# A change to a kernel

A Trainium2 kernel in raw Bass. Each change is traced through the code before it is run; then its result is given, and at the end why.

## The inputs

From the reference program:

~~~python
D_MODEL = 1024
BATCH = 1
SEQ = 256
DEPTH = 2
GRID_W = 64
CTX_LEN = 256
EPS = 1e-6
POOL_WINDOWS = (2, 4, 8, 16)
POOL_GROUPS = 4
POOL_GROUP_DIM = D_MODEL // 16
POOL_WIDTH = POOL_GROUPS * POOL_GROUP_DIM
SGU_CHUNK = 128
SGU_HEADS = 4
SGU_HEAD_DIM = D_MODEL // 16
SGU_WIDTH = SGU_HEADS * SGU_HEAD_DIM
NA_HEAD_DIM = 64
NA_HEADS = D_MODEL // 128
NA_WIDTH = NA_HEADS * NA_HEAD_DIM
NA_KH = 8
NA_KW = 16
ROPE_THETA = 10000.0
N_BRANCH = 3
D_FF = 4 * D_MODEL
P_END = POOL_WIDTH
U_END = P_END + SGU_WIDTH
VS_END = U_END + SGU_WIDTH
Q_END = VS_END + NA_WIDTH
K_END = Q_END + NA_WIDTH
V_END = K_END + NA_WIDTH
PROJ_COLS = V_END + N_BRANCH * D_MODEL
SPLIT_POINTS = (P_END, U_END, VS_END, Q_END, K_END, V_END)
N_MIXERS = 3
D_FF_2 = 4 * D_MODEL
NORM_EPS = 1e-6
ROPE_BASE = 10000.0
A_HEADS = 8
A_DQK = D_MODEL // (2 * A_HEADS)
A_DV = D_MODEL // A_HEADS
A_CHUNK = 128
A_IN = 2 * A_HEADS * A_DQK + A_HEADS * A_DV + D_MODEL + 4 * A_HEADS
SWA_HEADS = 16
def setup_inputs(seed=0):
    out = dict(first_inputs(seed))
    for name, value in second_inputs(seed + 1).items():
        if name != "x":
            out[name + "_2"] = value
    return out
def setup_inputs(seed=0):
    import zlib
    import numpy as np
    out = dict(_drawn_inputs(seed))
    spreads = {}
    factors = {'na_rpb': 7.042,
     'norm_mix_2': 6.592,
     'norm_ffn_2': 4.599,
     'mlstm_head_norm_2': 8.0,
     'swa_sink_2': 8.0,
     'final_norm_2': 2.797}
    for name, (base, spread) in spreads.items():
        noise = np.random.default_rng([zlib.crc32(name.encode()), seed]).standard_normal(out[name].shape)
        drawn = base * np.exp(spread * noise) if base else spread * noise
        out[name] = jnp.asarray(drawn.astype(out[name].dtype))
    for name, factor in factors.items():
        out[name] = (out[name] * factor).astype(out[name].dtype)
    return out
~~~

## The kernel

This version passes the check below. Parts that the changes do not touch are left out, as marked.

~~~python
from contextlib import ExitStack
import numpy as np
import concourse.bass as bass
from concourse import mybir
F32 = mybir.dt.float32
F32R = mybir.dt.float32r
ALU = mybir.AluOpType
ACT = mybir.ActivationFunctionType
AX_X = mybir.AxisListType.X
P = 128
D = 1024
KC = D // P
LAT = 256
CTX = 256
ALL = LAT + CTX
# ... lines 16 to 19 left out
HD = 64
QSCALE = HD ** -0.5
RPB_H, RPB_W = 15, 31
LN_EXP = "natural_log_exp_and_others"
# ... lines 24 to 29 stand in the diff
V_COND = 0
V_BMOD = V_COND + 2 * KC * 2
V_N1 = V_BMOD + 4 * 48
# ... lines 33 to 36 left out
V_GB = V_HN + MH
# ... lines 38 to 43 left out
def make_plan():
    phases = []
    hunits = []
    bank_of, nth = [], []
# ... lines 48 to 57 left out
    def phase(kind, tiles=(), units=0, mods=(), per=1, twice=(), at=None, splits=0, extra=None, banks=(0, 1, 2, 3), halves=(), spread=False, **kw):
        ph = dict(kind=kind, norm=n["norm"], head=n["head"], x=n["x"], s=n["s"], u=n["u"], mu=n["mu"], **kw)
        mods = list(mods)
        steps, rest = [], None
        for i, e in enumerate(tiles):
            st = dict(i=i, s=n["s"] if e is not None else None, u=n["u"], units=e or 0, mods=[], modu=None, modkey=None, parts=[], late=False,
                      half=i in halves, extra=(extra or {}).get(i, ()))
            n["s"] += e is not None
            add_units((e or 0) + len(st["extra"]), banks)
            if at is None or i in at:
                count = 2 if i in twice else per
                st["mods"], mods = mods[:count], mods[count:]
            st["parts"] = [(key, range(2 if spread else 4)) for key in st["mods"]]
            if rest is not None:
                st["parts"].append((rest, range(2, 4)))
            rest = st["mods"][-1] if spread and st["mods"] else None
            full = [key for key, ks in st["parts"] if key[2] and ks[-1] == 3]
            assert len(full) < 2 or kind == "mod0"
            if full:
                st["modu"], st["modkey"] = n["mu"], full[0]
                n["mu"] += 1
            steps.append(st)
        assert not mods and rest is None
        add_units(units, banks)
        n["x"] += splits
        ph.update(steps=steps, end=n["u"])
        if kind == "to_h":
# ... lines 85 to 90 stand in the diff
            n["sq"] += ph["squares"] != "first"
            n["sq7"] += ph["squares"] != "first"
        phases.append(ph)
        return ph
    def blocks(layer, first, last):
        return [(layer, b, half) for b in range(first, last) for half in range(2)]
# ... lines 97 to 101 left out
    for layer in range(4):
        block, l = layer // 2, layer % 2
        cols = ALL if l == 0 else LAT
        nt = cols // P
        base = dict(layer=layer, block=block, l=l, cols=cols)
# ... lines 107 to 109 left out
        n["norm"] += 1
        if block == 0:
            phase("b1_in", tiles=(nt, 2, nt, 2, 2, 2, 2, 4, 4), extra=small,
                  mods=blocks(0, 4, 8) if l == 0 else (), at=range(1, 9), **base)
            if layer == 1:
                phase("load_ctx", block=1)
# ... lines 116 to 125 stand in the diff
            phase("to_h", tiles=(2,) * 4, src="m", gate=2, name="m_out", **base)
        else:
            turns = lambda *cs: tuple(("rope", c) for c in cs)
            phase("s_in", tiles=(2, 2, 2, 4, 2), extra={2: turns(0, 1), 3: turns(8, 9), 4: turns(2, 3)}, **base)
            phase("s_heads", tiles=(2,), extra={0: turns(4, 5, 6, 7)}, banks=(0,), **base)
            n["head"] += 8
            k = n["turn"] % 4
# ... lines 133 to 150 stand in the diff
def build(nc, io):
    plan, bank_of, nth = make_plan()
    ctx = ExitStack()
    with ctx:
        def sb(name, shape, dtype=F32):
            return ctx.enter_context(nc.sbuf_tensor(name, shape, dtype))
        def sem(name):
            return ctx.enter_context(nc.semaphore(name))
        ring = sb("ring", [P, SLOTS, TILE])
        w_h = sb("w_h", [P, 2, TILE], F32R)
        w_l = sb("w_l", [P, 2, TILE], F32R)
        h = sb("h", [P, KC, ALL])
        with nc.sbuf_tensor("hid", [P, 32, 512], F32) as hid:
# ... lines 164 to 170 stand in the diff
        windows = sb("windows", [P, MH, RPB_WIN])
        with nc.sbuf_tensor("x0_h", [P, 4, 512], F32R) as x0_h, nc.sbuf_tensor("x0_l", [P, 4, 512], F32R) as x0_l:
            pass
        mask_r = x0_l[:, 3, :].rearrange("p (q n) -> p q n", q=2)
        ident_r = x0_l[:, 2, LAT:LAT + P]
        work = sb("work", [P, 6, 1024])
        scr = work[:, 1:3, :].rearrange("p b (q n) -> p b q n", q=2)
        pt = work[:, 0:4:3, :].rearrange("p b (q k n) -> p b q k n", q=2, k=4)
        aux = sb("aux", [P, A_SIZE])
        ident = sb("ident", [P, P])
        unit = sb("unit", [P, 5])
        final_w = sb("final_w", [P, KC])
        mean_d = unit[:, 1:2].broadcast_to([P, P])
# ... lines 184 to 186 left out
        mod = sb("mod", [P, 2, 48, 2])
        gain = sb("gain", [P, 2, 2, KC, 2])
# ... lines 189 to 206 left out
        PS = ctx.enter_context(nc.psum_tensor("PS", [P, 8, 512], F32))
# ... lines 208 to 213 left out
        gate = big[:, 12:16, :]
# ... lines 215 to 239 left out
        ssum = pt[:, 0, 0, :, :].rearrange("p b n -> p (b n)")
        nrm = scr[:, 1, :, :]
        weighted = (sqb[:, 0, 0:LAT], sqb[:, 1, 0:LAT], nrm[:, 1, 0:LAT])
        rs = pt[:, 1, 0, :, :].rearrange("p b n -> p (b n)")
# ... lines 244 to 249 left out
        s_mcol = sem("mod_columns_ready")
# ... lines 251 to 265 left out
        s_unit = sem("unit_done")
        s_free = [sem(f"bank_evacuated_{i}") for i in range(4)]
        s_silu = sem("silu_ready")
        s_silu_a = sem("silu_sigmoid")
        s_sq = sem("square_sum_ready")
        s_sqm = sem("mean_square_done")
        s_rstd = sem("inverse_deviation_ready")
        s_sq7 = sem("last_square_ready")
# ... lines 274 to 278 left out
        s_fsum = sem("final_squares_summed")
        s_fmean = sem("final_mean_square_done")
# ... lines 281 to 286 stand in the diff
        s_ff = sem("hidden_ready")
        s_bias = sem("bias_ready")
# ... lines 289 to 336 left out
        def view8(t):
            return t.rearrange("p (k n) -> p k n", k=8)
# ... lines 339 to 350 left out
        for ph in plan:
# ... lines 352 to 407 left out
        tiles, split_raw, mod_raw = [], {}, {}
# ... lines 409 to 420 left out
                    what, count = "mod", 1 + sum(x[0] == "mod" for x in tiles)
# ... lines 422 to 433 left out
        for ph in plan:
# ... lines 435 to 447 left out
        for ph in plan:
# ... lines 449 to 472 left out
        for ph in plan:
# ... lines 474 to 487 left out
        def wait_units(eng, n):
            for b in range(4):
                done = bank_of[:n].count(b)
                if done > 0:
                    eng.wait_ge(s_free[b], done)
        def wait_unit(eng, u):
            eng.wait_ge(s_free[bank_of[u]], nth[u] + 1)
        def norm_item(ph, j):
            parts = segs(ph["width"])
# ... lines 497 to 502 stand in the diff
            return sq_[:, c, :] if c < 8 else sk[:, c - 8, 0:LAT]
        def unit_parts(ph, i):
# ... lines 505 to 507 left out
            return pair, slice(c0 + P * qt, c0 + P * qt + P), slice(c0, ALL), tiles
# ... lines 509 to 533 left out
        mod_unit_of = {st["modkey"][:2]: st["modu"] for ph in plan for st in ph["steps"] if st["modkey"]}
        summed = {}
        for ph in plan:
# ... lines 537 to 540 left out
        before = None
        for ph in plan:
# ... lines 543 to 644 left out
        def _(pe):
            pe.wait_ge(s_vec, 48)
            def tile(st):
                pe.wait_ge(s_wl, 2 * st["s"] + 1)
                return w_h[:, st["s"] % 2, :], w_l[:, st["s"] % 2, :]
            def second_half(st):
                pe.wait_ge(s_wl, 2 * st["s"] + 2)
            def bank(u):
                if nth[u] > 0:
                    pe.wait_ge(s_free[bank_of[u]], nth[u])
                return PS[:, bank_of[u], :]
            def product(out, stat, mov, start, stop):
                kw = dict(skip_group_check=True)
                nc.tensor.matmul(out, stat[0], mov[0], start=start, stop=False, **kw)
                nc.tensor.matmul(out, stat[0], mov[1], start=False, stop=False, **kw)
                return nc.tensor.matmul(out, stat[1], mov[0], start=False, stop=stop, **kw)
# ... lines 661 to 670 left out
            def tokm(st, u, w, tt):
# ... lines 672 to 677 left out
                mm.then_inc(s_unit, 1)
            def both_parts(form, st, w, j, k):
                n = form.get("n", 256)
                if form["stays"]:
                    stat = [form.get("view", view8)(x)[:, k, P * j:P * j + P] for x in w]
                    mov = [x[:, k, 0:n] for x in (a_h, a_l)]
                    return (stat[0], mov[0]), (stat[1], mov[0]), (stat[0], mov[1])
                stat = [x[:, k, P * j:P * j + P] for x in (a_h, a_l)]
                mov = [view8(x)[:, k, :] for x in w]
                return (stat[0], mov[0]), (stat[0], mov[1]), (stat[1], mov[0])
            def first_tiles(need, *tiles):
                ws = [tile(st) for st, _ in tiles]
                outs = [[bank(st["u"] + j)[:, 0:form.get("n", 256)] for j in range(st["units"])] for st, form in tiles]
                def chunk(i, k):
                    st, form = tiles[i]
                    kw = dict(skip_group_check=True)
                    pe.wait_ge(s_xh, need + k + 1)
                    if k == KC // 2:
                        second_half(st)
                    for j in range(st["units"]):
                        a, b, _ = both_parts(form, st, ws[i], j, k)
                        nc.tensor.matmul(outs[i][j], a[0], a[1], start=(k == 0), stop=False, **kw)
                        nc.tensor.matmul(outs[i][j], b[0], b[1], start=False, stop=False, **kw)
                    pe.wait_ge(s_xl, need + k + 1)
                    for j in range(st["units"]):
                        c = both_parts(form, st, ws[i], j, k)[2]
                        mm = nc.tensor.matmul(outs[i][j], c[0], c[1], start=False, stop=(k == KC - 1), **kw)
                        if k == KC - 1:
                            mm.then_inc(s_unit, 1)
                joint = range(KC // 2) if len(tiles) == 2 else ()
                for k in joint:
                    for i in range(2):
                        chunk(i, k)
                for i, (st, _) in enumerate(tiles):
# ... lines 712 to 717 stand in the diff
            def row_products(st):
                for key in st["mods"]:
                    w, b, half = view4(raw_slot(pe, mod_raw[key])), key[1], key[2]
# ... lines 721 to 732 left out
            def first_squares():
# ... lines 734 to 737 left out
                mm.then_inc(s_sqm, 1)
            def mod_unit(st, columns=None):
                if st["modu"] is None or by_dots(st["modkey"]):
                    return
                key = st["modkey"]
                pe.wait_ge(s_mtile, mod_count[key])
                if st["modu"]:
                    pe.wait_ge(s_mcol, columns or st["modu"])
                for s in range(mod_vectors(st["modkey"])):
                    for c in range(4):
                        mm = nc.tensor.transpose(PS[:, 6 + s, P * c:P * c + P], acc_of(key)[:, s, P * c:P * c + P], ident[:, :])
                mm.then_inc(s_mcsum, 1)
# ... lines 750 to 759 left out
                tiles = s_in["steps"] if c not in (6, 7) else ph["steps"]
# ... lines 761 to 765 left out
            def small_unit(ph, u, what, i):
# ... lines 767 to 770 left out
                elif what == "pool":
# ... lines 772 to 779 left out
                    mm.then_inc(s_unit, 1)
                elif what == "wp":
                    wait_unit(pe, ph["steps"][4]["u"] + 2 + i)
                    wp = aux[:, A_WP + P * i:A_WP + P * i + P]
                    nc.tensor.matmul(bank(u)[:, 0:cols], wp, pooled[:, i, 0:cols],
                                     start=True, stop=True).then_inc(s_unit, 1)
                else:
# ... lines 787 to 801 left out
                    mm.then_inc(s_unit, 1)
            for ph in plan:
                kind, u = ph["kind"], ph["u"]
                cols = ph.get("cols")
                if kind == "mod0":
# ... lines 807 to 814 left out
                    mod_unit(b3, columns=1)
                    nc.tensor.transpose(PS[0:32, 5, 0:P], silu[:, :, :, :].rearrange("p b k v -> p (b k v)"), ident[:, :]
                                        ).then_inc(s_srow, 1)
# ... lines 818 to 824 stand in the diff
                            pe.wait_ge(s_sqctx, 1)
                            nc.tensor.matmul(PS[:, 5, 0:CTX], mean_d, ssum[:, LAT:ALL], start=True, stop=True
                                             ).then_inc(s_sqmc, 1)
                            w = LAT
                        pe.wait_ge(s_sq, ph["sq"] + 1)
                        nc.tensor.matmul(PS[:, 4, 0:w], mean_d, ssum[:, 0:w], start=True, stop=False)
                        pe.wait_ge(s_sq7, ph["sq7"] + 1)
                        nc.tensor.matmul(PS[:, 4, 0:w], mean_d, nrm[:, 0, 0:w], start=False, stop=True
                                         ).then_inc(s_sqm, 1)
# ... lines 834 to 838 left out
                elif kind == "b1_in":
                    steps = ph["steps"]
                    tok, chans = dict(stays=False), dict(stays=True, n=cols)
# ... lines 842 to 845 left out
                    for i, st in list(enumerate(steps))[1 + ph["l"]:]:
# ... lines 847 to 857 left out
                        for e, (what, j) in enumerate(st["extra"]):
                            small_unit(ph, u + st["units"] + e, what, j)
                        mod_unit(st)
# ... lines 861 to 867 stand in the diff
                            fm(st, st["u"] + c, w, slice(P * c, P * c + P), from_a, cols)
                        mod_unit(st)
                elif kind in ("mix", "post"):
# ... lines 871 to 1196 left out
        def _(act):
            act.wait_ge(s_vec, 48)
            steps = [0]
            def step(ins):
                steps[0] += 1
                ins.then_inc(s_act, 1)
                act.wait_ge(s_act, steps[0])
            def copy_unit(u, out, src_cols, func=ACT.Copy, m=P, **kw):
                act.wait_ge(s_unit, u + 1)
                nc.scalar.activation(out, PS[0:m, bank_of[u], src_cols], func, **kw).then_inc(s_free[bank_of[u]], 1)
# ... lines 1207 to 1210 left out
            def round_w(n):
                if n >= NSPLIT or n < rounded[0]:
                    return
                rounded[0] = n + 1
                raw = raw_slot(act, split_raw[n])
                if n >= 2:
                    act.wait_ge(*release[n - 2])
                for c in split_cols(n):
                    nc.scalar.activation(w_h[:, n % 2, c], raw[:, c], ACT.Copy).then_inc(s_wh, 1)
            def round_half(n, i):
                rounded[0] = n + i
                raw = raw_slot(act, split_raw[n])
                act.wait_ge(*release[n - 2])
                c = split_cols(n)[i]
                nc.scalar.activation(w_h[:, n % 2, c], raw[:, c], ACT.Copy).then_inc(s_wh, 1)
# ... lines 1226 to 1230 left out
            def round_hidden(ph, g):
# ... lines 1232 to 1237 left out
                nc.scalar.activation(hidden_pair(g)[0][:, :, 0:cols],
                                     hid[:, 4 * (g % 8):4 * (g % 8) + 4, 0:cols], ACT.Copy).then_inc(s_xh, 1)
            def rounded_norm(ph, j):
                k, parts = norm_item(ph, j)
                act.wait_ge(s_nrm, ph["nrm"] + j + 1)
                for s, c in parts:
# ... lines 1244 to 1249 stand in the diff
            for b in range(2):
                c0 = V_COND + b * 2 * KC
# ... lines 1252 to 1254 left out
            for ph in plan:
                kind, u = ph["kind"], ph["u"]
                cols = ph.get("cols")
                if kind == "mod0":
                    def copy_rows(i):
                        act.wait_ge(s_mtpe, 2 * i + 2)
                        nc.scalar.activation(mod_rows[:, i, :], PS[0:2, i, :], ACT.Copy).then_inc(s_mrow, 1)
# ... lines 1262 to 1264 left out
                    act.wait_ge(s_sqm, 1)
                    inverse_root(rs[:, 0:ALL], PS[:, 4, 0:ALL]).then_inc(s_rstd, 1)
# ... lines 1267 to 1269 left out
                elif kind == "norm":
                    n0 = ph["norm"]
                    w = ph["width"]
                    first = ph["squares"] == "first"
# ... lines 1274 to 1281 left out
                    if ph["squares"] == "joined":
                        act.wait_ge(s_sqmc, 1)
                        inverse_root(rs[:, LAT:ALL], PS[:, 5, 0:CTX]).then_inc(s_rctx, 1)
                        act.wait_ge(s_sqm, n0 + 1)
                        inverse_root(rs[:, 0:LAT], PS[:, 4, 0:LAT], unit[:, 4:5]).then_inc(s_rstd, 1)
                    elif not first:
                        act.wait_ge(s_sqm, n0 + 1)
                        inverse_root(rs[:, 0:w], PS[:, 4, 0:w]).then_inc(s_rstd, 1)
                    which, b = ph["which"], ph["block"]
                    if not ph["final"]:
                        act.wait_ge(s_mcol, mod_unit_of[ph["layer"], 6 * which + 3] + 1)
                    for k in range(0 if ph["final"] else KC):
# ... lines 1294 to 1299 stand in the diff
                        if ph["l"] == 0 and i == 3:
                            act.wait_ge(s_srow, 1)
                            step(nc.scalar.activation(silu_rows, PS[0:32, 5, 0:P], ACT.Copy))
# ... lines 1303 to 1312 left out
                        for j in range(st["units"]):
# ... lines 1314 to 1319 left out
                            elif i in (3, 4):
                                act.wait_ge(s_unit, u + j + 1)
                                nc.scalar.activation(
                                    qT[:, 2 * (i - 3) + j, 0:cols].rearrange("p (q n) -> p q n", n=P)[:, :, ::-1],
                                    PS[:, bank_of[u + j], 0:cols].rearrange("p (q n) -> p q n", n=P), ACT.Copy,
                                    scale=QSCALE).then_inc(s_free[bank_of[u + j]], 1)
                            elif i >= 7:
                                copy_unit(u + j, v_tm[:, j, 256 * (i - 7):256 * (i - 7) + 256], slice(0, 256))
# ... lines 1328 to 1333 stand in the diff
                elif kind == "to_h" and ph["src"] == "ff":
# ... lines 1335 to 1342 stand in the diff
                    nc.scalar.preload_act_table_set(EXP_TANH)
                    def exps(i):
# ... lines 1345 to 1349 left out
                        for a in range(2):
                            ins = nc.scalar.activation(scr[:, 0, a, 0:nk], PS[:, 4 + a, 0:nk], ACT.Exp,
                                                       bias=nmax[:, x % 2, a:a + 1],
# ... lines 1353 to 1397 left out
                elif kind == "post":
                    def round_y(c):
# ... lines 1400 to 1403 left out
                        nc.scalar.activation((m_h if c < 4 else a_h)[:, c, 0:cols], yT[:, c, 0:cols], ACT.Copy,
                                             scale=0.5).then_inc(s_xh, 1)
# ... lines 1406 to 1415 left out
                elif kind == "m_in":
                    for i, st, u in steps_of(ph):
# ... lines 1418 to 1433 left out
                        if i == 0:
                            act.wait_ge(s_unit, u + 1)
                            for j in range(4):
                                ins = nc.scalar.activation(G[:, j, :], PS[32 * j:32 * j + MH, bank_of[u], :], ACT.Identity,
                                                           bias=vec[32 * j:32 * j + MH, V_GB:V_GB + 1])
                            ins.then_inc(s_free[bank_of[u]], 1)
                            wait_unit(act, u)
                        for j in range(st["units"] if 1 <= i < 5 else 0):
                            copy_unit(u + j, (mq if i < 3 else mk)[:, 2 * ((i - 1) % 2) + j, :], slice(0, 512),
                                      scale=1.0 if i < 3 else QSCALE)
# ... lines 1444 to 1561 left out
        def _(dve):
            dve.wait_ge(s_vec, 48)
            steps = [0]
            def step(ins):
                steps[0] += 1
                ins.then_inc(s_dve, 1)
                dve.wait_ge(s_dve, steps[0])
# ... lines 1569 to 1573 left out
            def split_w(n):
                if n >= NSPLIT or n < split[0]:
                    return
                split[0] = n + 1
                for i, c in enumerate(split_cols(n)):
                    dve.wait_ge(s_wh, 2 * n + i + 1)
                    if n >= 2:
                        dve.wait_ge(*release[n - 2])
                    V.tensor_tensor(w_l[:, n % 2, c], ring[:, slot_of[split_raw[n]], c],
                                    w_h[:, n % 2, c].bitcast(F32), ALU.subtract).then_inc(s_wl, 1)
            def split_half(n, i):
                split[0] = n + i
                c = split_cols(n)[i]
                dve.wait_ge(s_wh, 2 * n + i + 1)
                V.tensor_tensor(w_l[:, n % 2, c], ring[:, slot_of[split_raw[n]], c],
                                w_h[:, n % 2, c].bitcast(F32), ALU.subtract).then_inc(s_wl, 1)
# ... lines 1590 to 1644 left out
            def mod_columns(st):
# ... lines 1646 to 1667 left out
                if b in (3, 9):
                    which = 0 if b == 3 else 1
# ... lines 1670 to 1699 left out
            def rotate(ph, u, c):
# ... lines 1701 to 1707 left out
                dve.wait_ge(s_unit, u + 1)
                V.tensor_tensor(tmp, tiles_of(PS[:, bank_of[u], 0:LAT]), sin, ALU.mult)
                step(V.tensor_tensor(x, x, cos, ALU.mult))
                V.tensor_tensor(x, x, tmp, ALU.add).then_inc(s_free[bank_of[u]], 1)
                wait_unit(dve, u)
            def sine_part(u, r):
                dve.wait_ge(s_unit, u + 1)
                if r >= 2:
                    dve.wait_ge(s_rot, r - 1)
                V.tensor_tensor(turned[:, r % 2, :], PS[:, bank_of[u], 0:LAT], aux[:, A_ROPE + LAT:A_ROPE + 2 * LAT],
                                ALU.mult).then_inc(s_free[bank_of[u]], 1)
# ... lines 1719 to 1737 left out
            def rest_norm(ph, j):
                k, parts = norm_item(ph, j)
                dve.wait_ge(s_xh, ph["x"] + j + 1)
                for s, c in parts:
                    ins = V.scalar_tensor_tensor(
                        out=a_l[:, k, c], in0=nrm[:, j % 2, c],
# ... lines 1744 to 1749 stand in the diff
                    scaled(ph, KC + j + 1)
                    rest_norm(ph, KC + j)
                    rest_norm(ph, KC + j + 1)
            def normed_gate_input(ph):
# ... lines 1754 to 1758 left out
                sq = pt[:, 0, :, :, :].rearrange("p a b n -> p (a b n)").rearrange("p (t n) -> p t n", t=4)[:, 0:nt, :]
# ... lines 1760 to 1766 left out
                V.tensor_tensor(x, x, inv.unsqueeze(2).broadcast_to([P, nt, 256]), ALU.mult).then_inc(s_sgu, 1)
            def small_unit(ph, u, what, c):
# ... lines 1769 to 1772 left out
                elif what == "wp":
                    dve.wait_ge(s_unit, u + 1)
# ... lines 1775 to 1777 left out
                    V.scalar_tensor_tensor(out=m_l[:, c, 0:cols], in0=src, scalar=vec[:, v:v + 1],
                                           in1=hi.bitcast(F32), op0=ALU.mult, op1=ALU.subtract
                                           ).then_inc(s_free[bank_of[u]], 1)
                else:
                    dve.wait_ge(s_unit, u + 1)
# ... lines 1783 to 1793 left out
            for ph in plan:
# ... lines 1795 to 1800 left out
                    mod_tile(b3["mods"][0], b3, [None, None])
                    mod_columns(b1)
                    mod_tile(b3["mods"][1], b3, [None, None])
# ... lines 1804 to 1809 left out
                elif kind == "norm":
                    n0, w = ph["norm"], ph["width"]
                    first = ph["squares"] == "first"
                    if not ph["final"] and not first:
                        split_w(ph["s"] + 1)
                    if ph["squares"] == "joined":
                        dve.wait_ge(s_mcol, mod_unit_of[2, 3] + 1)
                        step(V.tensor_tensor(gain[:, 0, 0, :, 0], gain[:, 0, 0, :, 0], vec[:, V_FIN:V_FIN + KC], ALU.mult))
                        dve.wait_ge(s_rctx, 1)
                    dve.wait_ge(s_rstd, n0 + 1)
                    if not ph["final"]:
                        dve.wait_ge(s_mcol, mod_unit_of[ph["layer"], 6 * ph["which"] + 3] + 1)
                    if ph["final"]:
# ... lines 1823 to 1827 left out
                        V.scalar_tensor_tensor(out=h[:, KC - 1, 0:LAT], in0=h[:, KC - 1, 0:LAT], scalar=last_gain,
                                               in1=rs[:, 0:LAT], op0=ALU.mult, op1=ALU.mult).then_inc(s_fin, 1)
# ... lines 1830 to 1832 left out
                    for k in range(KC):
                        rest_norm(ph, k)
                        if k + 2 < KC:
                            scaled(ph, k + 2)
                        if first and k == 0:
# ... lines 1838 to 1843 stand in the diff
                            context_norm(plan[plan.index(ph) - 1], CTX_CHUNKS[i])
                        if ph["l"] == 1 and i == 2:
# ... lines 1846 to 1855 left out
                elif kind == "mix":
                    n = len(ph["heads"])
                    tiles, per = ph["steps"], n // 4
                    s0, lat0 = ph["s"], n - 8
                    def rowmax(i):
# ... lines 1861 to 1864 left out
                        if nk == ALL:
                            dve.wait_ge(s_bias, nbias(ph, i - lat0) + 1)
                            add = bias[:, :, LAT * (i % 2):LAT * (i % 2) + LAT]
# ... lines 1868 to 1932 left out
                elif kind == "post":
# ... lines 1934 to 1941 left out
                    for i, st, u in steps_of(ph):
# ... lines 1943 to 1945 left out
                        for j in range(4 if i >= 3 else 0):
                            c = 4 * (i - 3) + j
                            wait_unit(dve, gate_unit(c))
                            dve.wait_ge(s_unit, u + j + 1)
                            gt, y = gate_a[:, c, 0:cols], yT[:, c, 0:cols]
                            V.scalar_tensor_tensor(out=gt, in0=gt, scalar=1.0, in1=PS[:, bank_of[u + j], 0:cols],
                                                   op0=ALU.add, op1=ALU.mult).then_inc(s_free[bank_of[u + j]], 1)
                            if c >= 4:
                                wait_unit(dve, u + j)
                                dve.wait_ge(s_ys, KC * ph["l"] + c + 1)
                                V.tensor_tensor(y, y, gt, ALU.add).then_inc(s_y47, 1)
# ... lines 1957 to 1959 left out
                elif kind == "to_h":
                    dve.wait_ge(s_mcol, mod_unit_of[ph["layer"], 2 * ph["gate"] + 1] + 1)
                    if ph["src"] == "m":
                        dve.wait_ge(s_hfin, KC)
                    if ph["src"] == "ff" and ph["layer"] == 1:
# ... lines 1965 to 1973 stand in the diff
                            for s, cc in segs(cols):
                                ins = V.scalar_tensor_tensor(
                                    out=h[:, c, cc], in0=PS[:, bank_of[u + j], cc],
                                    scalar=mod[:, ph["layer"] % 2, 8 * ph["gate"] + c, s:s + 1],
                                    in1=h[:, c, cc], op0=ALU.mult, op1=ALU.add)
                            ins.then_inc(s_free[bank_of[u + j]], 1)
                            if ph["src"] == "ff" and ph["layer"] == 1:
                                wait_unit(dve, u + j)
# ... lines 1982 to 1993 stand in the diff
                elif kind == "m_in":
                    def scan_rows(d):
# ... lines 1996 to 2173 left out
                def step(ins):
                    steps[0] += 1
                    ins.then_inc(s_pool, 1)
                    pool.wait_ge(s_pool, steps[0])
# ... lines 2178 to 2320 left out
    for base in (0, HD):
# ... lines 2322 to 2358 left out
    for cc, cx in (("c", "c_ctx"), ("c_2", "c_ctx_2")):
# ... lines 2360 to 2401 left out
~~~

## The check

Each version is built for the chip and then run in the instruction-level simulator with its race detector on. The run must end, and the outputs must be finite and agree with the reference within bounds. A version can fail by a data race, a semaphore race, a deadlock, NaN or inf, wrong values, a read of memory that it has not written, or a refusal by the build. The simulator fills memory that was never written with NaN and refuses most reads of bytes that still belong to an earlier tile.

## Change 1, to the kernel above

~~~diff
--- before.py
+++ after.py
@@ -24,6 +24,8 @@
 EXP_TANH = "exp_and_others"
 RPB_WIN = 5 * RPB_W + GRID
 SLOTS = 4
+RAW_FIRST = (0, 1, 2, 3)
+URAW = ALL + 2
 TILE = 2048
 MH = 8
 MDV = D // MH
@@ -85,6 +87,7 @@
             hunits[:] = [st["u"] + c for st in steps for c in range(st["units"])]
         if kind == "norm":
             ph["hunits"] = list(hunits)
+            ph["raw"] = False
             ph["squares"] = {0: "first", 4: "joined"}.get(n["norm"], "layer")
             ph["sq"], ph["sq7"], ph["nrm"] = n["sq"], n["sq7"], n["nrm"]
             n["nrm"] += KC * ph["passes"]
@@ -116,10 +119,9 @@
             heads = ([("ctx", h) for h in range(8)] if l == 0 else []) + [("lat", h) for h in range(8)]
             phase("mix", tiles=(2, 2, 4) * 4 + (2,), halves=(2, 5, 8, 11), banks=(0, 1, 2), heads=heads, **base)
             n["head"] += len(heads)
-            phase("post", tiles=(2, 2, 2, 4, 4), splits=KC, mods=blocks(0, 8, 9) if l == 0 else (),
+            phase("post", tiles=(2, 2, 2, 4, 4), splits=KC, mods=blocks(0, 8, 10) if l == 0 else (),
                   heads=heads, **base)
-            phase("to_h", tiles=(2,) * 4, src="y", gate=2, name="w_o",
-                  mods=blocks(0, 9, 10) if l == 0 else (), **base)
+            phase("to_h", tiles=(2,) * 4, src="y", gate=2, name="w_o", **base)
         elif l == 0:
             phase("m_in", tiles=(1,) + (2,) * 4 + (4,), halves=(0,), mods=blocks(2, 9, 10), at=(3, 4), **base)
             phase("m_heads", tiles=(2, 4, 2, 4, 2, 4, 2), banks=(0, 1, 2), splits=KC, **base)
@@ -133,18 +135,20 @@
             phase("to_h", tiles=(2,) * 4, src="attn", gate=2, name="s_out",
                   banks=tuple((2, 3, 0, 1)[(j - k) % 4] for j in range(4)), **base)
         phase("norm", final=False, which=1, width=cols, passes=1, splits=KC, **base)
+        phases[-1]["raw"] = layer in RAW_FIRST
         n["norm"] += 1
         spread = layer == 1
         in_ff1, at1, in_ff2, at2 = {
-            0: (blocks(0, 10, 12) + blocks(1, 0, 8), range(16), blocks(1, 8, 12) + blocks(2, 2, 5) + blocks(2, 0, 2), range(16)),
-            1: (blocks(2, 5, 7) + [(2, 7, 0)], range(1, 15, 3), [(2, 7, 1)] + blocks(2, 8, 9), range(0, 9, 4)),
-            2: (blocks(2, 10, 12) + blocks(3, 0, 6), range(16), blocks(3, 6, 12), range(12)),
+            0: (blocks(0, 10, 12) + blocks(1, 0, 8), range(2, 16), blocks(1, 8, 12) + blocks(2, 2, 5) + blocks(2, 0, 2), range(16)),
+            1: (blocks(2, 5, 7) + [(2, 7, 0)], range(2, 15, 3), [(2, 7, 1)] + blocks(2, 8, 9), range(0, 9, 4)),
+            2: (blocks(2, 10, 12) + blocks(3, 0, 6), range(2, 16), blocks(3, 6, 12), range(12)),
             3: ((), (), (), ())}[layer]
-        phase("ff1", tiles=(2,) * 16, mods=in_ff1, at=at1, twice=(3, 7, 11, 15) if layer == 0 else (), spread=spread, **base)
+        phase("ff1", tiles=(2,) * 16, mods=in_ff1, at=at1, twice={0: (3, 5, 7, 9, 11, 13), 2: (5, 11)}.get(layer, ()), spread=spread, **base)
         phase("to_h", tiles=((0,) * 7 + (4,)) * 2, splits=16, mods=in_ff2, at=at2, twice=(2, 6) if layer == 0 else (), spread=spread, src="ff", gate=5, name="ff2", **base)
         if layer == 0:
             phases[-1]["steps"][-1]["late"] = True
         if layer == 3:
+            assert all(ph["raw"] for ph in phases if ph["kind"] == "norm" and ph["which"] == 1 and ph["layer"] in RAW_FIRST)
             phase("norm", final=True, which=2, width=LAT, passes=1, **base)
             n["norm"] += 1
     return phases, bank_of, nth
@@ -164,7 +168,11 @@
             pass
         m_h = sb("m_h", [P, KC, 512], F32R)
         m_l = sb("m_l", [P, KC, 512], F32R)
+        with nc.sbuf_tensor("raw_h", [P, KC, URAW], F32R) as raw_h, nc.sbuf_tensor("raw_l", [P, KC, URAW], F32R) as raw_l:
+            pass
         big = sb("big", [P, 16, 512])
+        sb("raw_tail", [P, 32])
+        shifted = sb("shifted", [P, 4, 2])
         a_h = sb("a_h", [P, KC, 512], F32R)
         a_l = sb("a_l", [P, KC, 512], F32R)
         bias = sb("bias", [P, 2, 512])
@@ -281,6 +289,9 @@
         s_frs = sem("final_inverse_deviation_ready")
         s_hfin = sem("latents_final_normed")
         s_nrm = sem("normed_ready")
+        s_rawh = sem("unnormed_rounded")
+        s_rawl = sem("unnormed_split")
+        s_scaledu = sem("unit_scaled_by_deviation")
         s_dve = sem("dve_step")
         s_act = sem("act_step")
         s_pool = sem("pool_step")
@@ -497,6 +508,14 @@
             return j % KC, (parts if ph["passes"] == 1 else parts[j // KC:j // KC + 1])
         def segs(width):
             return [(0, slice(0, LAT))] + ([(1, slice(LAT, ALL))] if width == ALL else [])
+        def raw_count(ph):
+            return (KC + 1) * sum(layer in RAW_FIRST for layer in range(ph["layer"]))
+        def raw_units(ph):
+            return sum((2 if layer % 2 == 0 else 4) for layer in RAW_FIRST if layer < ph["layer"])
+        def raw_cols(s):
+            return slice(0, LAT) if s == 0 else slice(LAT + 2, ALL + 2)
+        def norm_after(ph):
+            return plan[plan.index(ph) + 1]
         def rope_chunk(ph, c):
             if ph["block"] == 0:
                 return (qT if c < 4 else kT)[:, c % 4, 0:LAT]
@@ -712,6 +731,29 @@
                     for k in range(len(joint), KC):
                         chunk(i, k)
                     mod_unit(st)
+            def raw_tiles(ph, tiles):
+                n0, norm = raw_count(ph), plan[plan.index(ph) - 1]
+                w, wide = norm["width"], norm["width"] == ALL
+                for i, st in enumerate(tiles):
+                    ws = tile(st)
+                    outs = [bank(st["u"] + c)[:, 0:LAT + 2] for c in range(2)]
+                    for k in range(KC):
+                        if k == KC // 2:
+                            second_half(st)
+                        pe.wait_ge(s_rawl, n0 + k + 2)
+                        for c in range(2):
+                            stat = [view8(x)[:, k, P * c:P * c + P] for x in ws]
+                            mm = product(outs[c], stat, [x[:, k, 0:LAT + 2] for x in (raw_h, raw_l)], k == 0, k == KC - 1)
+                            if wide:
+                                mm = product(PS[:, 5, LAT * c:LAT * c + LAT], stat,
+                                             [x[:, k, LAT + 2:ALL + 2] for x in (raw_h, raw_l)], k == 0, k == KC - 1)
+                            if k == KC - 1:
+                                mm.then_inc(s_unit, 1)
+                        if i == 0 and k == (1 if wide else 2):
+                            pe.wait_ge(s_sq7, norm["sq7"] + 1)
+                            nc.tensor.matmul(PS[:, 4, 0:w], mean_d, nrm[:, 0, 0:w], start=True, stop=True
+                                             ).then_inc(s_sqm, 1)
+                    mod_unit(st)
             def stay_awake(n, spare_bank=7):
                 for _ in range(n):
                     nc.tensor.transpose(PS[:, spare_bank, 0:P], ident[:, :], ident[:, :])
@@ -818,7 +860,7 @@
                     pe.wait_ge(s_const, CONST)
                 elif kind == "norm":
                     w = ph["width"]
-                    if ph["squares"] == "first":
+                    if ph["squares"] == "first" or ph["raw"]:
                         pass
                     else:
                         if ph["squares"] == "joined":
@@ -861,7 +903,10 @@
                 elif kind == "ff1":
                     steps, chans = ph["steps"], dict(stays=True, n=cols)
                     together = 2 if ph["l"] == 1 else 1
-                    first_tiles(ph["x"] - KC, *((st, chans) for st in steps[:together]))
+                    if ph["layer"] in RAW_FIRST:
+                        raw_tiles(ph, steps[:together])
+                    else:
+                        first_tiles(ph["x"] - KC, *((st, chans) for st in steps[:together]))
                     for st in steps[together:]:
                         w = tile(st)
                         for c in range(2):
@@ -1244,6 +1289,26 @@
                     ins = nc.scalar.activation(a_h[:, k, c], nrm[:, j % 2, c], ACT.Identity,
                                                bias=mod[:, ph["layer"] % 2, 24 * ph["which"] + k, s:s + 1])
                 ins.then_inc(s_xh, 1)
+            def round_raw(ph, c):
+                if c == 0:
+                    act.wait_ge(s_mcol, mod_unit_of[ph["layer"], 9] + 1)
+                wait_unit(act, ph["steps"][c // 2]["u"] + c % 2)
+                if c == 0:
+                    shift = mod[:, ph["layer"] % 2, 24:24 + KC, 0:1 + (ph["l"] == 0)]
+                    if ph["l"]:
+                        shift = shift.broadcast_to([P, KC, 2])
+                    nc.scalar.activation(raw_h[:, :, LAT:LAT + 2], shift, ACT.Copy).then_inc(s_rawh, 1)
+                for s, cc in segs(ph["cols"]):
+                    ins = nc.scalar.activation(raw_h[:, c, raw_cols(s)], h[:, c, cc], ACT.Copy,
+                                               scale=gain[:, ph["layer"] % 2, 1, c, s:s + 1])
+                ins.then_inc(s_rawh, 1)
+            def shifted_relu(ph, i):
+                act.wait_ge(s_scaledu, raw_units(ph) + i + 1)
+                u = ph["steps"][i // 2]["u"] + i % 2
+                for s, cc in segs(ph["cols"]):
+                    x = hid[:, i, cc]
+                    ins = nc.scalar.activation(x, x, ACT.Relu, bias=shifted[:, i, s:s + 1])
+                ins.then_inc(s_free[bank_of[u]], 1)
             def load_rows(hh):
                 nc.scalar.dma_start(decay_rows[hh % 2], rows_dram[hh, :, :].partition_broadcast(P)
                                     ).then_inc(s_rows[hh % 2], 16)
@@ -1294,6 +1359,13 @@
                         rounded_norm(ph, k)
                         if first and k == 5:
                             round_w(1)
+                        if ph["raw"]:
+                            if ph["l"] == 1 and k == 1:
+                                round_w(ph["s"] + 2)
+                                shifted_relu(norm_after(ph), 0)
+                                shifted_relu(norm_after(ph), 1)
+                            elif ph["l"] == 0 and k in (4, 5):
+                                round_half(ph["s"] + 2, k - 4)
                 elif kind == "b1_in":
                     nt = cols // P
                     for i, st, u in steps_of(ph):
@@ -1328,6 +1400,10 @@
                 elif kind == "ff1":
                     for i, st, u in steps_of(ph):
                         for c in range(2):
+                            if ph["layer"] in RAW_FIRST and i < 1 + ph["l"]:
+                                if i == ph["l"]:
+                                    shifted_relu(ph, 2 * i + c)
+                                continue
                             copy_unit(u + c, hid[:, 2 * i + c, 0:cols], slice(0, cols), ACT.Relu)
                         if i == 12:
                             round_hidden(ph, 0)
@@ -1335,8 +1411,12 @@
                     for i, st, u in steps_of(ph):
                         round_hidden(ph, i + 1)
                 elif kind == "to_h":
+                    raw = ph["layer"] in RAW_FIRST
                     for i, st, u in steps_of(ph):
-                        pass
+                        for c in range(2 * i - 2, 2 * i) if raw and i else ():
+                            round_raw(ph, c)
+                    for c in (6, 7) if raw else ():
+                        round_raw(ph, c)
                 elif kind == "mix":
                     n = len(ph["heads"])
                     tiles, per, y0 = ph["steps"], n // 4, KC * ph["l"]
@@ -1744,6 +1824,29 @@
                         scalar=mod[:, ph["layer"] % 2, 24 * ph["which"] + k, s:s + 1],
                         in1=a_h[:, k, c].bitcast(F32), op0=ALU.add, op1=ALU.subtract)
                 ins.then_inc(s_xl, 1)
+            def rest_raw(ph, c):
+                n0 = raw_count(ph)
+                if c == 0:
+                    dve.wait_ge(s_rawh, n0 + 1)
+                    shift = mod[:, ph["layer"] % 2, 24:24 + KC, 0:1 + (ph["l"] == 0)]
+                    if ph["l"]:
+                        shift = shift.broadcast_to([P, KC, 2])
+                    V.tensor_tensor(raw_l[:, :, LAT:LAT + 2], shift, raw_h[:, :, LAT:LAT + 2].bitcast(F32), ALU.subtract
+                                    ).then_inc(s_rawl, 1)
+                dve.wait_ge(s_rawh, n0 + c + 2)
+                for s, cc in segs(ph["cols"]):
+                    ins = V.scalar_tensor_tensor(out=raw_l[:, c, raw_cols(s)], in0=h[:, c, cc],
+                                                 scalar=gain[:, ph["layer"] % 2, 1, c, s:s + 1],
+                                                 in1=raw_h[:, c, raw_cols(s)].bitcast(F32), op0=ALU.mult, op1=ALU.subtract)
+                ins.then_inc(s_rawl, 1)
+            def scale_unit(ph, i):
+                u = ph["steps"][i // 2]["u"] + i % 2
+                dve.wait_ge(s_unit, u + 1)
+                V.tensor_copy(shifted[:, i, :], PS[:, bank_of[u], LAT:LAT + 2])
+                for s, cc in segs(ph["cols"]):
+                    src = PS[:, bank_of[u], 0:LAT] if s == 0 else PS[:, 5, LAT * i:LAT * i + LAT]
+                    ins = V.tensor_tensor(hid[:, i, cc], src, rs[:, cc], ALU.mult)
+                ins.then_inc(s_scaledu, 1)
             def context_norm(ph, chunks):
                 for j in chunks[::2]:
                     scaled(ph, KC + j)
@@ -1838,6 +1941,16 @@
                             split_half(0, 1)
                         elif first and k == 5:
                             split_w(1)
+                        if ph["raw"]:
+                            if ph["l"] == 1 and k == 1:
+                                scale_unit(norm_after(ph), 0)
+                                scale_unit(norm_after(ph), 1)
+                                split_w(ph["s"] + 2)
+                            elif k == KC - 1:
+                                for i in range(2):
+                                    scale_unit(norm_after(ph), 2 * ph["l"] + i)
+                                    if ph["l"] == 0:
+                                        split_half(ph["s"] + 2, i)
                 elif kind == "b1_in":
                     for i, st, u in steps_of(ph):
                         if ph["l"] == 1 and i in CTX_CHUNKS:
@@ -1965,9 +2078,12 @@
                         fin = vec[:, V_FIN:V_FIN + KC]
                         step(V.tensor_tensor(final_w[:, :], fin, fin, ALU.mult))
                         step(V.tensor_scalar(final_w[:, :], final_w[:, :], EPS, None, ALU.add))
+                    raw = ph["src"] != "ff" and ph["layer"] in RAW_FIRST
                     for i, st, u in steps_of(ph):
                         if ph["src"] == "ff" and i + 1 < 16:
                             rest_hidden(ph, i + 1)
+                        for c in range(2 * i - 2, 2 * i) if raw and i else ():
+                            rest_raw(ph, c)
                         for j in range(st["units"]):
                             c = (2 * i + j) if ph["src"] != "ff" else 4 * (i // 8) + j
                             dve.wait_ge(s_unit, u + j + 1)
@@ -1982,12 +2098,19 @@
                                 weighted_square(c)
                             elif c == KC - 1:
                                 wait_unit(dve, u + j)
-                                V.tensor_tensor(nrm[:, 0, 0:cols], h[:, c, 0:cols], h[:, c, 0:cols], ALU.mult
-                                                ).then_inc(s_sq7, 1)
+                                square = nrm[:, 0, 0:cols]
+                                ins = V.tensor_tensor(square, h[:, c, 0:cols], h[:, c, 0:cols], ALU.mult)
+                                if raw:
+                                    step(ins)
+                                    dve.wait_ge(s_sq, norm_after(ph)["sq"] + 1)
+                                    ins = V.tensor_tensor(square, square, ssum[:, 0:cols], ALU.add)
+                                ins.then_inc(s_sq7, 1)
                             if st["late"]:
                                 key = st["parts"][-1][0]
                                 last = [None, None] if j == 0 else last
                                 mod_tile(key, st, last, range(j, j + 1))
+                    for c in (6, 7) if raw else ():
+                        rest_raw(ph, c)
                 elif kind == "ff1":
                     for _ in steps_of(ph):
                         pass
~~~

### Trace

1. The diff, in order.
- Constants: `RAW_FIRST` is layers 0 to 3, and `URAW` is 514.
- Plan: `ph["raw"]` is added. Block 9 of layer 0 moves into "post", which already had block 8. The ff1 mods start at step 2 with new `twice` sets.
- SBUF: `raw_h` and `raw_l` overlay `big` plus `raw_tail`, and `shifted` is new.
- Semaphores: `s_rawh`, `s_rawl`, `s_scaledu`, and helper counts.
- PE: `raw_tiles` uses unit banks 0..3, bank 5 for context, and bank 4 for the mean. The norm phase now passes when raw, and ff1 calls `raw_tiles`.
- ACT: `round_raw` and `shifted_relu`, with calls in norm, ff1 and to_h.
- DVE: `rest_raw` and `scale_unit`, with calls in norm and to_h. The last square now also adds `ssum`.

2. Do the plan's assertions hold?
- Layer 0 ff1 has 4 + 16 = 20 mods. `range(2, 16)` gives 14 steps and `twice` adds 6, making 20.
- Layer 2 has 4 + 12 = 16 mods against 14 + 2.
- Layer 1 has 5 mods at steps 2, 5, 8, 11, 14. Its spread remainder from step 14 lands on 15.
- Post takes 4 mods on steps 0..3 of 5.
- A doubled step holds two consecutive halves, so exactly one of them has `key[2]` set, and `len(full) < 2` holds. The assertions are met.

3. Space: `raw_h` and `raw_l` take 8·514·4 = 16448 B each, 32896 B together. `big` is 16·512·4 = 32768 B, and `raw_tail` adds 128 B, again 32896 B. The overlay ends exactly where `raw_tail` ends. `shifted` adds 32 B. Growth is small.

4. Does anything still use `big` when `round_raw` writes it? ACT starts chunk 0 after `wait_unit(act, ph["steps"][c // 2]["u"] + c % 2)`, which means a to_h unit has been evacuated. The views of `big` are mostly left out, so no finding rests on them. Printed to_h operands for "y" are rounded into `m_h` and `a_h`.

5. Do the raw counts agree? `round_raw` gives one `s_rawh` for the shift columns and one per chunk, 9 a layer, and `rest_raw` gives 9 on `s_rawl`. `raw_count` is 9 per earlier layer. PE at k waits for n0 + k + 2: 2 at k = 0, 6 at k = 4, 9 at k = 7. DVE at c = 0 waits for n0 + 1 and then n0 + 2. `s_scaledu` rises by 2, 4, 2, 4, matching `raw_units`.

6. Can PE, ACT and DVE block one another?
- The mean matmul at k = 1 (wide) or k = 2 needs `s_sq7`. DVE gives it at c = 7, after pool's `s_sq`, before `rest_raw(6)` and `rest_raw(7)`.
- Those two wait for ACT chunks 6 and 7, which wait only for evacuated units.
- ACT then waits for `s_sqm`, which PE has already queued ahead of its wait for chunk 7.
- On narrow layers, DVE at k = 1 scales units 0 and 1, and ACT's `shifted_relu` follows. Units 2 and 3 come at k = 7.
- No cycle shows in the printed lines.

7. Is the mean right? `square` becomes chunk 7's square plus `ssum`, and `step(ins)` orders the same-engine read. One matmul into bank 4 with `start=True, stop=True` replaces two. The total is unchanged.

8. Are the evacuation operands legal?
- `scale_unit` reads one PSUM operand with `rs` in SBUF, so there is one PSUM input.
- `shifted` gets PSUM columns 256 and 257, the products with the shifts. ACT reads it after `s_scaledu`, on the later DVE instruction.
- The algebra is relu(rs·W(gain·h) + W·shift), as intended.

9. Does each accumulation survive in its bank? The latent product writes 258 columns of unit c's own bank, one group per bank. On wide layers the second product is `product(PS[:, 5, LAT * c:LAT * c + LAT], stat, ..., k == 0, k == KC - 1)`. Both c = 0 and c = 1 therefore live in bank 5, at columns 0:256 and 256:512, on all 128 partitions. The k loop is outermost, so both groups are open together. The run:
- k = 0, c = 0: the first matmul starts, and three products settle in columns 0:256.
- k = 0, c = 1: the first matmul again has `start=True`. The Trainium skill's PSUM page says that such a matmul clears the written bits over the whole 2 KiB bank in the quadrants it writes, leaving data in place. Bits of columns 0:256 are cleared; 256:512 are then set.
- k = 1, c = 0: `start=False`, but columns 0:256 have clear bits, so the first product overwrites chunk 0's sum. The remaining two add.
- k = 1, c = 1: bits are set, so it accumulates.
- k = 4 and k = 7: both accumulate.

Unit 0's context columns therefore hold chunks 1..7 only, while unit 1's hold all 8. The two groups occupy disjoint columns, but both start, and that is the failing form.

10. Does anything stop or hide this? `kw = dict(skip_group_check=True)` inside `product` suppresses the group check. Every location holds written, finite data, so NaN does not follow. `scale_unit` at i = 0 takes `PS[:, 5, 0:256]` into `hid[:, 0, LAT:ALL]`. Thus 128 of 4096 hidden features lose an eighth of their input for all 256 context tokens, in layers 0 and 2. Later attention reads the context, so the latents change. The kernel's split high and low products suggest close bounds.

11. Do later ff1 tiles read `a_h` too early? `first_tiles` carried waits on `s_xh` and `s_xl`; for its moving operand `raw_tiles` waits only for `s_rawl`. Layer 0's step 1 then calls `fm(..., from_a, cols)`. Its weight tile s + 1 is split before the normalisation loop, so that wait does not cover `a_l`. The bodies of `fm` and `from_a` are left out, so whether they wait cannot be read. This is a serious possible race, but not an established one.

12. Ranking: the bank 5 loss is present on every schedule and follows from printed lines alone. The `a_h` race depends on unseen lines. The forecast is that the kernel builds and runs, but its finite outputs miss the reference.

Verdict before the run: it gives wrong values (chance of passing: 6 in 100).

### Result

The version failed with a data race.

~~~text
RaceCondition: Single-core race (core 0)
READ(a_h) without proper synchronization with prior op WRITE(a_h) which is Activation instruction #225, but this READ is only synchronized with Activation instructions through #221.
Prior Instruction I-15112 : ACT Activation wait:S[normed_ready]>=9 out=[dt.float32r@a_h_set:[[4096, 128], [1, 256]]] in=[dt.float32@work_set+2048:[[6144, 128], [1, 256]], dt.float32@mod_set+48:[[192, 128], [1, 1]], 1, 0] func=ActivationFunctionType.Identity 
Current Instruction I-3193 :  PE Matmult wait:S[bank_evacuated_2]>=27 out=[dt.float32@PS_set+1024:[[4096, 128], [1, 512]]] in=[dt.float32r@a_h_set:[[4096, 128], [1, 512]], dt.float32r@w_h_set:[[4096, 128], [1, 128]]] start_tensor_calc=True stop_tensor_calc=False tile_size=(128, 128) tile_position=(0, 0) 
~~~

## Trying a fix

Step 11 found it: the PE read in `ff1` step 1 (bank 2) lacks `s_xh`/`s_xl` waits, so ACT #225, chunk 0's write of `a_h`, lies past #221. Step 9's second start in bank 5 also needs mending; the patch also widens the `s_unit` wait ahead of `scale_unit`'s read there.

~~~diff
--- before.py
+++ after.py
@@ -747,5 +747,5 @@
                             if wide:
                                 mm = product(PS[:, 5, LAT * c:LAT * c + LAT], stat,
-                                             [x[:, k, LAT + 2:ALL + 2] for x in (raw_h, raw_l)], k == 0, k == KC - 1)
+                                             [x[:, k, LAT + 2:ALL + 2] for x in (raw_h, raw_l)], k == 0 and c == 0, k == KC - 1)
                             if k == KC - 1:
                                 mm.then_inc(s_unit, 1)
@@ -906,4 +906,6 @@
                     if ph["layer"] in RAW_FIRST:
                         raw_tiles(ph, steps[:together])
+                        pe.wait_ge(s_xh, ph["x"])
+                        pe.wait_ge(s_xl, ph["x"])
                     else:
                         first_tiles(ph["x"] - KC, *((st, chans) for st in steps[:together]))
@@ -1842,5 +1844,5 @@
             def scale_unit(ph, i):
                 u = ph["steps"][i // 2]["u"] + i % 2
-                dve.wait_ge(s_unit, u + 1)
+                dve.wait_ge(s_unit, u + 1 + (1 if ph["l"] == 0 and i == 0 else 0))
                 V.tensor_copy(shifted[:, i, :], PS[:, bank_of[u], LAT:LAT + 2])
                 for s, cc in segs(ph["cols"]):
~~~

`ph["x"]` is the count after the norm's eight chunks, the last value `first_tiles` waits for, so both waits cover all of `a_h` and `a_l`. They follow the raw tiles, which the norm's unit waits need, so no cycle forms. In bank 5 the one start clears both column ranges, and unit 1 first overwrites, then adds. No space or count changes. The remaining risk is a race over `big` behind left-out lines, hidden by the first message. Chance of passing: 70 in 100.

The patched version passed the check.

The run confirms that the patch passes the check; it was not run on a chip. The two waits at `ph["x"]` cure the race. They hold the first tile after the raw tiles until all eight chunks are split, as the waits in `first_tiles` did before the change; the raw tiles themselves still start chunk by chunk on `s_rawl`. That `fm` makes the read rests on its left-out body. The start flag and the wider `s_unit` wait were not tested alone, so neither is proven. All of the change is kept.

## Why change 1 failed

Only semaphores order engines, as the Trainium skill's architecture overview states. Before the change, `first_tiles` ran on step 0. Its `pe.wait_ge(s_xh, need + k + 1)` and the `s_xl` wait reached all eight chunks, which covered every later tile on PE's queue. After it, `raw_tiles` stood in that place, and for step 1 of layer 0 neither `tile(st)` nor a bank evacuation orders the writes of `a_h`. A chip could read old `a_h` too (not run).

The trace in hindsight. Step 11 found the very place, then dropped it as "not an established one" because the bodies of `fm` and `from_a` are not printed. The printed call `fm(st, st["u"] + c, w, slice(P * c, P * c + P), from_a, cols)` passes no `s_xh` count, the only wait that the loop prints ahead of it is in `tile(st)`, and `first_tiles` was the waiter that the hunk bypassed. Step 12 should have ranked this race first. Its forecast that the kernel runs to finite wrong outputs was false, since the run ended on the race.

Step 8 called `scale_unit` legal but did not ask who else uses bank 5. `dve.wait_ge(s_unit, u + 1)` alone does not cover unit 1's last matmuls there, but DVE's earlier `s_xh` waits in `rest_norm` do, since ACT's `round_half` after chunk 4 waits for both units. The patched version waits for one unit more at `i == 0` on wide layers.

Step 9's lost partial sum follows from the Trainium skill's PSUM page. The patched version no longer has it, with `k == 0 and c == 0`. No run shows this fault alone.

To carry over. When a change replaces the first consumer in a queue, list the waits that consumer performed for the ones behind it, and check that each later read of the same buffer is still covered. When two products share a PSUM bank in the same quadrants, check the start flags and that no read of one can overlap a write of the other.
